# A change to a kernel

A Trainium2 kernel in raw Bass. Each change is traced through the code before it is run; then its result is given, and at the end why.

## The inputs

From the reference program:

~~~python
D_MODEL = 1024
BATCH = 1
SEQ = 1024
DEPTH = 1
CTX_LEN = 256
GRID_W = 64
D_MIX = D_MODEL
RET_HEADS = 4
RET_DK = 64
RET_DV = 128
D_RET_QK = RET_HEADS * RET_DK
D_RET_V = RET_HEADS * RET_DV
FOURIER_GROUPS = 4
FOURIER_CH = 128
D_FOURIER = FOURIER_GROUPS * FOURIER_CH
D_IN = 2 * D_RET_QK + 3 * D_RET_V + D_FOURIER
D_FF = 2816
RET_CHUNK = 128
ROPE_BASE = 10000.0
N_MOD = 9
EPS = 1e-6
kernel_name = "hybrid_retention_fourier_macaron_dit_block"
_drawn_inputs = setup_inputs
def setup_inputs(seed: int = 0) -> dict:
    key = jax.random.key(seed)
    ks = jax.random.split(key, 18)
    f32 = jnp.float32
    nrm = lambda k, shape, s: (jax.random.normal(k, shape, f32) * s)
    gain = lambda k, shape: 1.0 + 0.02 * jax.random.normal(k, shape, f32)
    base_decay = jnp.log(1.0 - 2.0 ** (-5.0 - jnp.arange(RET_HEADS, dtype=f32)))
    ret_log_decay = base_decay[None, None, :] * (1.0 + 0.05 * jax.random.normal(ks[11], (DEPTH, 2, RET_HEADS), f32))
    return {
        "x": nrm(ks[0], (BATCH, SEQ, D_MODEL), 1.0),
        "c": nrm(ks[1], (BATCH, D_MODEL), 1.0),
        "ctx": nrm(ks[2], (BATCH, CTX_LEN, D_MODEL), 1.0),
        "c_ctx": nrm(ks[3], (D_MODEL,), 1.0),
        "w_mod": nrm(ks[4], (DEPTH, D_MODEL, N_MOD * D_MODEL), 0.5 * D_MODEL ** -0.5),
        "b_mod": nrm(ks[5], (DEPTH, N_MOD * D_MODEL), 0.02),
        "norm_ffn1": gain(ks[6], (DEPTH, D_MODEL)),
        "w13_ffn1": nrm(ks[7], (DEPTH, D_MODEL, 2 * D_FF), D_MODEL ** -0.5),
        "w2_ffn1": nrm(ks[8], (DEPTH, D_FF, D_MODEL), D_FF ** -0.5),
        "norm_mix": gain(ks[9], (DEPTH, D_MODEL)),
        "w_in": nrm(ks[10], (DEPTH, D_MODEL, D_IN), D_MODEL ** -0.5),
        "ret_log_decay": ret_log_decay,
        "w_out": nrm(ks[12], (DEPTH, D_MIX, D_MODEL), D_MIX ** -0.5),
        "norm_ffn2": gain(ks[13], (DEPTH, D_MODEL)),
        "w13_ffn2": nrm(ks[14], (DEPTH, D_MODEL, 2 * D_FF), D_MODEL ** -0.5),
        "w2_ffn2": nrm(ks[15], (DEPTH, D_FF, D_MODEL), D_FF ** -0.5),
        "norm_final": gain(ks[16], (D_MODEL,)),
    }
def setup_inputs(seed=0):
    import zlib
    import numpy as np
    out = dict(_drawn_inputs(seed))
    spreads = {}
    factors = {'norm_ffn1': 8.0, 'norm_mix': 32.967, 'norm_ffn2': 22.326, 'norm_final': 8.366}
    for name, (base, spread) in spreads.items():
        noise = np.random.default_rng([zlib.crc32(name.encode()), seed]).standard_normal(out[name].shape)
        drawn = base * np.exp(spread * noise) if base else spread * noise
        out[name] = __import__('jax').numpy.asarray(drawn.astype(out[name].dtype))
    for name, factor in factors.items():
        out[name] = (out[name] * factor).astype(out[name].dtype)
    return out
~~~

## The kernel

This version passes the check below. Parts that the changes do not touch are left out, as marked.

~~~python
from contextlib import ExitStack
import numpy as np
import concourse.bass as bass
from concourse import mybir
from concourse.alu_op_type import AluOpType as ALU
F32 = mybir.dt.float32
F32R = mybir.dt.float32r
ACT = mybir.ActivationFunctionType
P = 128
D = 1024
KT = D // P
SEQ, CTX = 1024, 256
# ... lines 13 to 16 left out
NMOD = 9
H, DK, DV = 4, 64, 128
FG, FC = 4, 128
CH = 128
NCH, NCC = SEQ // CH, CTX // CH
EPS = 1e-6
SLOTS = 3
UNIT = 1024
HALF = 512
NQ = SEQ // 4
UP_UNITS = 6
U_FFN1 = 0
U_MIX = U_FFN1 + UP_UNITS * GROUPS
MIX_GROUPS = (("fu", 4), ("kc", 0), ("vc", 1), ("qk", 0), ("v", 1), ("gf", 2), ("gb", 3))
U_DFT = U_MIX + 4 * len(MIX_GROUPS)
U_OUT = U_DFT + 4
# ... lines 33 to 38 stand in the diff
class Ffn:
    def __init__(self, tag, u0, chunks, gate, with_mods):
        self.tag, self.u0, self.chunks, self.gate, self.with_mods = tag, u0, chunks, gate, with_mods
        self.C = len(chunks)
        self.spans = ((0, 3, 2), (3, NMOD - 2, 1), (NMOD - 2, GROUPS - 1, 0)) if with_mods else ((0, GROUPS - 1, 0),)
class Norm:
    def __init__(self, tag, chunks, shift, scale, gain):
# ... lines 46 to 48 left out
        self.at = {x: n for n, x in enumerate(tiles)}
# ... lines 50 to 69 left out
ALL = LAT + ((1024, 256, 1),)
def slab_offset(nc, slab):
    return nc.lookup_mloc(slab.name).addr
def build(nc, t):
# ... lines 74 to 80 stand in the diff
                                           offset=base + 4 * offset)
        o = 0
        h_lat = place("h_lat", 0, o, shape=[KT, SEQ]); o += KT * SEQ
        O_HCTX = o
        h_ctx = place("h_ctx", 0, o, shape=[KT, CTX]); o += KT * CTX
# ... lines 86 to 91 stand in the diff
        O_R = o
        g_hi = place("g_hi", 0, o, F32R, [2, TOK]); o += 2 * TOK
        g_lo = place("g_lo", 0, o, F32R, [2, TOK]); o += 2 * TOK
        O_SCR = o
        silu_a = [place(f"silu_a{c}", 0, o + at, shape=[HALF // (1 + (c == 2))]) for c, at in enumerate((0, 512, 2048))]
        prod = [place(f"prod{c}", 0, o + at, shape=[HALF // (1 + (c == 2))]) for c, at in enumerate((1024, 1536, 2304))]
        mod_acc_ctx = place("mod_acc_ctx", 0, o + 2560, shape=[D]); o += 3584
        O_MS = o
        mod_stage = place("mod_stage", 0, o, shape=[2, UNIT]); o += 2 * UNIT
        def small(name, *shape):
            nonlocal o
            words = int(np.prod(shape))
# ... lines 104 to 110 stand in the diff
        atmp = small("atmp", KT, 2)
        ghalf = small("ghalf", 2, KT, 2)
        lg = small("lg", 2, H)
        pvec = small("pvec", 2)
        zeta = small("zeta", 2, H)
        dcs = small("dcs", H)
        stats = small("stats", 2 * H, 6)
        mv = small("mv", 2 * H, 2)
        rs = small("rs", 2 * H)
# ... lines 120 to 130 stand in the diff
        ab_out = place("ab_out", 0, O_R, shape=[4, UNIT])
        kc = place("kc", 0, O_R + 4096, shape=[NCC, H * DK])
        v = place("v", 0, O_R + 4608, shape=[NCH + NCC, HALF])
        ut = place("ut", 0, O_R + 4608, shape=[FG, SEQ])
        gbuf_a = place("gbuf_a", 0, O_R + 9728, shape=[2, HALF])
        gbuf_b = place("gbuf_b", 0, O_HCTX, shape=[4, HALF])
        q = O_X
        ret_hi = place("ret_hi", 0, q, F32R, [H, SEQ]); q += H * SEQ
        ret_lo = place("ret_lo", 0, q, F32R, [H, SEQ]); q += H * SEQ
# ... lines 140 to 147 left out
        kz = place("kz", 0, q, shape=[2, H, P]); q += 2048
        gin = place("gin", 0, q, shape=[2, 2, HALF]); q += 2048
        assert q <= O_X + 2 * KT * TOK
        qT = place("qT", 0, O_HCTX, shape=[H, CH])
# ... lines 152 to 168 stand in the diff
        stage_in = [sem(f"stage_in{i}") for i in range(SLOTS)]
        hi_done, lo_done, mix_unit = sem("hi_done"), sem("lo_done"), sem("mix_unit")
        mod_in = [sem(f"mod_in{i}") for i in range(2)]
        mod_mm, mod_ready = sem("mod_mm"), sem("mod_ready")
        gate_ready = sem("gate_ready")
        mod_chain = sem("mod_chain")
        ctx_in, x_in, small_in, cond_ready, ones_set = (sem(n) for n in ("ctx_in", "x_in", "small_in", "cond_ready", "ones_set"))
        pre_in = [sem(f"pre_in{i}") for i in range(4)]
        rope_in = sem("rope_in")
        dve_step, act_prep = sem("dve_step"), sem("act_prep")
        FFN = [Ffn("1", U_FFN1, ALL, 0, True), Ffn("2", U_FFN2, LAT, 1, False)]
        for f in FFN:
            f.up_done, f.silu_done, f.mult_done, f.ghi_done, f.glo_done, f.down_done, f.acc_done = (
                sem(n + f.tag) for n in ("up_done", "silu_done", "mult_done", "ghi_done", "glo_done", "down_done", "acc_done"))
# ... lines 183 to 189 stand in the diff
            n = Norm(tag, chunks, shift, scale, gain)
            squares, sums, scaled = SPOTS[tag]
            n.square = [place(f"square{j}_{tag}", 0, at, shape=[HALF]) for j, at in enumerate(squares)]
            n.total = [place(f"total{c}_{tag}", 0, at, shape=[chunks[c][1]]) for c, at in enumerate(sums)]
            n.scaled = [place(f"scaled{j}_{tag}", 0, at, shape=[HALF]) for j, at in enumerate(scaled)]
            n.sq, n.add, n.stat, n.var, n.root, n.rec, n.t, n.hi, n.lo = (
                sem(s + "_" + tag) for s in ("n_sq", "n_add", "n_stat", "n_var", "n_root", "n_rec", "n_t", "n_hi", "n_lo"))
            NORM[tag] = n
        mix_mm, mix_act, mix_dve = sem("mix_mm"), sem("mix_act"), sem("mix_dve")
        ab_spill = [sem(f"ab_spill{i}") for i in range(4)]
        gate_spill = [sem(f"gate_spill{i}") for i in range(6)]
        rope_done = sem("rope_done")
        mask_in, dm_exp, dm_done = sem("mask_in"), sem("dm_exp"), sem("dm_done")
        kz_done, u_mm, u_ev, rec_done = sem("kz_done"), sem("u_mm"), sem("u_ev"), sem("rec_done")
        qq_done, t_mm, t_act, t_dve = sem("qq_done"), sem("t_mm"), sem("t_act"), sem("t_dve")
        s_mm, p_done, o_mm, var_done, root_done, rs_done = (sem(n) for n in ("s_mm", "p_done", "o_mm", "var_done", "root_done", "rs_done"))
# ... lines 206 to 213 stand in the diff
        def h_of(m, chunk):
            start, n, which = chunk
            return h_ctx[:, m, :] if which else h_lat[:, m, start:start + n]
        outs = []
        for name, _ in MIX_GROUPS:
            if name == "fu":
                outs += [("fu", n, (n,), "ad"[n % 2 == 0]) for n in range(8)]
            elif name == "kc":
                outs += [("kc", n, (n,), "a") for n in range(NCC)]
            elif name == "vc":
# ... lines 224 to 230 left out
        for n, (kind, i, banks, who) in enumerate(outs):
            counts[who] += 1
            before = [last_in_bank[b] for b in banks if b in last_in_bank]
            order[kind, i] = (n + 1, who, counts[who], before)
# ... lines 235 to 240 stand in the diff
            pe.matmul(out, wl, xh, start=start, stop=False)
            pe.matmul(out, wh, xl, start=False, stop=False)
            return pe.matmul(out, wh, xh, start=False, stop=stop)
        @block.sync
        def _(sp):
            def unit(u, src, more=0):
                s = u % SLOTS
                sp.wait_ge(lo_done, more + (u - SLOTS + 1 + LO_BIAS))
                sp.dma_start(stage[:, s, :], src).then_inc(stage_in[s], 16)
            sp.dma_start(cond[:, :, :], t["cond"]).then_inc(small_in, 16)
            sp.dma_start(b_mod[:, :], t["b_mod"]).then_inc(small_in, 16)
            sp.dma_start(gains[:, :, :], t["gains"]).then_inc(small_in, 16)
            for dst, name in ((ident[:, :], "ident"), (chan[:, :], "chan"), (pvec[:, :], "pvec")):
                sp.dma_start(dst, t[name]).then_inc(small_in, 16)
            sp.dma_start(lg[:, :, :], t["lg"]).then_inc(small_in, 16)
            for m in range(0, KT, 2):
                sp.dma_start(h_lat[:, m:m + 2, :], t["x"][m:m + 2].rearrange("m p c -> p m c")).then_inc(x_in, 16)
            sp.dma_start(h_ctx[:, :, :], t["ctx"].rearrange("m p c -> p m c")).then_inc(ctx_in, 16)
# ... lines 259 to 261 left out
            def mod_row(group, k):
                sp.wait_ge(mod_chain, KT * group + (k + 1))
                sp.dma_start(mod_stage[:, k % 2, :], t["w_mod"][bass.ds(KT * group + k, 1)].rearrange("o p c -> (o p) c"))\
                    .then_inc(mod_in[k % 2], 16)
            def ffn_units(f, w13, w2):
                def body(i, other_rows, first_rows):
                    for u in range(UP_UNITS):
                        src = w13[bass.ds(4 * i + u, 1)] if u < 4 else w2[bass.ds(2 * i + (u - 4), 1)]
# ... lines 270 to 284 left out
                with sp.Fori(NMOD - 1, GROUPS) as i:
                    body(i, False, False)
            ffn_units(FFN[0], t["w13_1"], t["w2_1"])
            for g, (name, cols) in enumerate(MIX_GROUPS):
                for u in range(4):
                    unit(U_MIX + 4 * g + u, t["w_in"][cols, u])
                if g == 0:
                    sp.wait_ge(NORM["m"].lo, KT * 3)
                    sp.dma_start(rope[:, :, :, :], t["rope"]).then_inc(rope_in, 16)
            for u in range(3):
                unit(U_DFT + u, t["dft"][u])
            sp.wait_ge(mix_mm, len(outs))
# ... lines 297 to 320 stand in the diff
            for c in range(2):
                for m in range(KT):
                    sp.wait_ge(fin_done, c * KT + m + 1)
                    sp.dma_start(t["out"][m, :, c * HALF:(c + 1) * HALF], h_lat[:, m, c * HALF:(c + 1) * HALF]).then_inc(stored, 16)
            sp.wait_ge(stored, 16 * 2 * KT)
        @block.tensor
        def _(pe):
            def sum_partitions(n, c):
                size = n.chunks[c][1]
                pe.wait_ge(n.add, n.added[c])
# ... lines 331 to 333 left out
            def mod_tile(w, col):
                for k in range(KT):
                    mm = pe.matmul(col, w[:, k * P:(k + 1) * P], cond[:, k, :], start=(k == 0), stop=(k == KT - 1))
                return mm
            def ffn(f, n, behind):
                C = f.C
                def down(i, c, m):
                    start, size, _ = f.chunks[c]
                    s4, s5 = (ring(f.u0 + u) % SLOTS for u in (4, 5))
                    step = c * KT + m
# ... lines 344 to 346 left out
                    if step < C:
                        pe.wait_ge(f.silu_done, 2 * C * i + (C + step + 1))
                    elif step < 2 * C:
                        pe.wait_ge(f.mult_done, 2 * C * i + (step + 1))
                    else:
                        pe.wait_ge(f.acc_done, KT * C * i + (step + 1))
                    w = slice(m * P, (m + 1) * P)
                    for j, s in enumerate((s4, s5)):
                        mm = mm3(pe, ps[:, b, 0:size], w_hi[:, s, w], w_lo[:, s, w],
                                 g_hi[:, j, start:start + size], g_lo[:, j, start:start + size], j == 0, j == 1)
                    mm.then_inc(f.down_done, 1)
                def body(i, mod, last=False):
                    for u in range(4):
                        s = ring(f.u0 + u) % SLOTS
                        pe.wait_ge(lo_done, UP_UNITS * i + (f.u0 + u + 1 + LO_BIAS))
                        for c, (start, size, _) in enumerate(f.chunks):
# ... lines 363 to 369 left out
                            for k in range(KT):
                                if u == 0:
                                    pe.wait_ge(n.lo, KT * c + k + 1)
                                w = slice(k * P, (k + 1) * P)
                                mm = mm3(pe, ps[:, b, 0:size], w_hi[:, s, w], w_lo[:, s, w],
                                         x_hi[:, k, start:start + size], x_lo[:, k, start:start + size], k == 0, k == KT - 1)
                            mm.then_inc(f.up_done, 1)
                    if mod:
                        pe.wait_ge(mod_chain, KT * i + (KT + 2))
                        pe.wait_ge(mod_ready, i + 2)
                        for n_ in range(KT):
                            for which in range(mod):
                                acc = mod_acc_ctx if which else mod_acc_lat
                                mm = pe.matmul(ps[:, 6, 2 * n_ + which:2 * n_ + which + 1], acc[:, n_ * P:(n_ + 1) * P],
                                               ones[:, 0:1], start=True, stop=True)
                        mm.then_inc(mod_mm, 1)
# ... lines 386 to 401 left out
            for n in range(2 * KT):
                if n % 4 == 0:
                    pe.wait_ge(pre_in[n // 4], 16)
                mm = mod_tile(mod_pre[:, n, :], ps[:, 4 + n // KT, 2 * (n % KT):2 * (n % KT) + 2])
# ... lines 406 to 416 left out
            for g, (name, _) in enumerate(MIX_GROUPS):
                for u in range(4):
# ... lines 419 to 421 left out
                    for kk in range(2):
# ... lines 423 to 430 left out
                        for n in range(n_out):
# ... lines 432 to 434 left out
                            if name == "fu":
                                fg, c = n // 2, n % 2
                                w = slice(w0 + fg * FC, w0 + (fg + 1) * FC)
                                mm = mm3(pe, ps[:, n, :], w_hi[:, s, w], w_lo[:, s, w],
                                         x_hi[:, k, c * HALF:(c + 1) * HALF], x_lo[:, k, c * HALF:(c + 1) * HALF], k == 0, k == KT - 1)
                            else:
# ... lines 441 to 443 left out
                                mm = mm3(pe, ps[:, bank, 0:w.stop - w.start], x_hi[:, k, tok], x_lo[:, k, tok],
                                         w_hi[:, s, w], w_lo[:, s, w], k == 0, k == KT - 1)
                            if k == KT - 1:
                                mm.then_inc(mix_mm, 1)
                    if u < 3:
                        mm.then_inc(mix_unit, 1)
                if name == "vc":
# ... lines 451 to 453 left out
                    for n in range(NCH):
                        banks_free("ab", n)
                        for fg in range(FG):
                            mm = pe.matmul(ps[:, 4 + 2 * (n % 2) + fg // 2, (fg % 2) * 2 * FC:(fg % 2 + 1) * 2 * FC],
                                           ut[:, fg, n * P:(n + 1) * P], chan[:, :], start=True, stop=True)
                        mm.then_inc(mix_mm, 1)
            pe.wait_ge(mix_act, MIX_A)
            pe.wait_ge(mix_dve, MIX_D)
            for n, st in enumerate(STATES):
# ... lines 463 to 465 left out
                for hd in range(H):
                    mm = pe.matmul(ps[:, 4 + n % 2, hd * DV:(hd + 1) * DV], kz[:, n % 2, hd, :],
                                   v[:, (NCH + st) if st < NCC else st - NCC, hd * DV:(hd + 1) * DV], start=True, stop=True)
                mm.then_inc(u_mm, 1)
            def turn(i):
# ... lines 471 to 475 left out
                for hd in range(H):
                    mm = pe.transpose(ps[0:DK, 1, hd * CH:(hd + 1) * CH], qk[:, i, (H + hd) * DK:(H + hd + 1) * DK], ident[:, :])
                mm.then_inc(t_mm, 1)
            def turn_y(i):
                pe.wait_ge(y_done, i + 1)
                if i:
                    pe.wait_ge(ylo_done, i)
                for hd in range(H):
                    mm = pe.transpose(ps[:, 3, hd * DV:(hd + 1) * DV], y[:, i % 2, hd, :], ident[:, :])
                mm.then_inc(y_mm, 1)
            pe.wait_ge(rope_done, NCH)
            turn(0)
            for i in range(NCH):
# ... lines 489 to 491 left out
                for hd in range(H):
                    mm = pe.matmul(ps[:, 2, hd * CH:(hd + 1) * CH], kT[0:DK, hd, :], qT[0:DK, hd, :], start=True, stop=True)
                mm.then_inc(s_mm, 1)
# ... lines 495 to 497 left out
                pe.wait_ge(t_dve, i + 1)
                if i >= 2:
                    pe.wait_ge(on_done, i - 1)
                elif i == 0:
                    pe.wait_ge(rec_done, NCH)
                for d in range(2):
                    rows = slice(d * DK, (d + 1) * DK)
                    prev = 1 + (i if d == 0 else NCH - 1 - i)
                    for hd in range(H):
                        o_ = ps[:, 4 + 2 * (i % 2) + d, hd * DV:(hd + 1) * DV]
                        pe.matmul(o_, pr[:, d, hd, :], v[:, i, hd * DV:(hd + 1) * DV], start=True, stop=False)
                        mm = pe.matmul(o_, qxT[rows, i % 2, hd, :], ust[rows, prev, hd * DV:(hd + 1) * DV], start=False, stop=True)
# ... lines 510 to 532 stand in the diff
                pe.wait_ge(lo_done, U + 1 + LO_BIAS)
                for c in range(2):
                    n = 2 * m + c
                    if n >= 4:
# ... lines 537 to 556 stand in the diff
                else:
                    r = n.add_at[c, m]
                    if r >= 2:
                        act.wait_ge(n.add, r - 1)
                    dst = n.square[r % 2][:, 0:n.chunks[c][1]]
                act.activation(dst, h_of(m, n.chunks[c]), ACT.Square).then_inc(n.sq, 1)
# ... lines 563 to 565 left out
            def normed_hi(n, c, m):
                if n.shift is None:
# ... lines 568 to 571 left out
                act.activation(x_hi[:, m, start:start + size], n.scaled[q % 3][:, 0:size], ACT.Identity,
                               bias=mods[:, n.shift, m, which:which + 1]).then_inc(n.hi, 1)
# ... lines 574 to 635 left out
            def copy_out(kind, i):
                mm, who, _, _ = order[kind, i]
# ... lines 638 to 646 left out
                elif kind == "ab":
# ... lines 648 to 652 left out
                    act.dma_start(ab_dram[i], ab_out[:, i % 4, :]).then_inc(ab_spill[i % 4], 16)
                elif kind == "qk":
                    if i == 1:
                        for n in range(4):
                            act.wait_ge(ab_spill[n], 32)
                    act.activation(qk[:, i, 0:H * DK], ps[:, i, 0:H * DK], ACT.Copy)
                    act.activation(qk[:, i, H * DK:HALF], ps[:, i, H * DK:HALF], ACT.Copy, scale=DK ** -0.5).then_inc(mix_act, 1)
                elif kind == "v":
                    act.activation(v[:, i, :], ps[:, i, :], ACT.Copy).then_inc(mix_act, 1)
# ... lines 662 to 684 left out
            for n, st in enumerate(STATES):
# ... lines 686 to 689 left out
                act.activation(ust[DK:P, bw, :], ps[DK:P, 4 + n % 2, :], ACT.Copy).then_inc(u_ev, 1)
# ... lines 691 to 701 left out
            def turned(i):
                act.wait_ge(t_mm, i + 1)
                if i:
                    act.wait_ge(t_dve, i)
                act.activation(qT[:, :, :], ps[:, 0, :].rearrange("p (h c) -> p h c", h=H), ACT.Copy).then_inc(q_turned, 1)
                act.activation(kT[0:DK, :, :], ps[0:DK, 1, :].rearrange("p (h c) -> p h c", h=H), ACT.Copy).then_inc(t_act, 1)
            def normalise(i):
                act.wait_ge(var_done, i + 1)
                act.activation(rs[:, :], rs[:, :], ACT.Sqrt).then_inc(root_done, 1)
                act.wait_ge(rs_done, i + 1)
                if i >= 2:
                    act.wait_ge(y_done, i - 1)
                for d in range(2):
                    for hd in range(H):
                        n = d * H + hd
                        a = act.activation(on[:, i % 2, d, hd, :], ps[:, 4 + 2 * (i % 2) + d, hd * DV:(hd + 1) * DV], ACT.Identity,
                                           scale=rs[:, n:n + 1], bias=nmr[:, n:n + 1])
                a.then_inc(on_done, 1)
            def y_hi(i):
                act.wait_ge(y_mm, i + 1)
# ... lines 722 to 749 stand in the diff
                hi(U_OUT + m + 3)
                for c in range(2):
                    act.wait_ge(out_acc, 2 * m + c + 1)
                    square(n, c, m)
# ... lines 754 to 756 left out
                for m in range(KT):
                    normed_hi(n, c, m)
            ffn(FFN[1], NORM["f"])
# ... lines 760 to 770 stand in the diff
                    return
                r = n.add_at[c, m]
                pool.wait_ge(n.sq, n.at[c, m] + 1)
                if r:
                    pool.wait_ge(n.add, r)
                pool.tensor_tensor(n.total[c][:, :], n.total[c][:, :], n.square[r % 2][:, 0:n.chunks[c][1]], ALU.add).then_inc(n.add, 1)
            def ffn(f, behind):
                end = f.u0 + UP_UNITS * GROUPS == U_END
                with pool.Fori(0, GROUPS - 1) as i:
                    for u in range(UP_UNITS):
                        lo(f.u0 + u + SLOTS, i)
# ... lines 782 to 792 left out
            for u in range(SLOTS):
                lo(u)
            ffn(FFN[0], NORM["m"])
            for u in range(U_MIX + SLOTS, U_DFT):
                lo(u)
            def gate(i):
                pool.wait_ge(on_done, i + 1)
                pool.wait_ge(gate_in[i % 2], 16 * (i // 2 + 1))
                o2 = on[:, i % 2, :, :, :].rearrange("p d h c -> p d (h c)")
                pool.tensor_tensor(o2, o2, gin[:, i % 2, :, :], ALU.mult).then_inc(gated, 1)
                pool.wait_ge(gated, i + 1)
# ... lines 804 to 820 stand in the diff
                    add_square(NORM["b"], c, m)
            ffn(FFN[1], NORM["f"])
        @block.vector
        def _(dve):
            steps = [0]
            def step(ins):
                steps[0] += 1
                ins.then_inc(dve_step, 1)
                dve.wait_ge(dve_step, steps[0])
# ... lines 830 to 839 left out
            def rsqrt(n, c):
                dve.wait_ge(n.stat, c + 1)
                r = n.total[c][:, :]
                dve.tensor_scalar(r, ps[:, 7 - c % 2, 0:n.chunks[c][1]], 1.0 / D, EPS, ALU.mult, ALU.add).then_inc(n.var, 1)
                dve.wait_ge(n.root, c + 1)
                dve.reciprocal(r, r).then_inc(n.rec, 1)
            def normed_lo(n, q):
                c, m = divmod(q, KT)
                start, size, which = n.chunks[c]
                dve.wait_ge(n.hi, q + 1)
                x = slice(start, start + size)
                dve.scalar_tensor_tensor(x_lo[:, m, x], n.scaled[q % 3][:, 0:size], mods[:, n.shift, m, which:which + 1],
                                         x_hi[:, m, x].bitcast(F32), ALU.add, ALU.subtract).then_inc(n.lo, 1)
            def normed(n, c, m):
# ... lines 854 to 861 left out
                if q >= 3:
                    dve.wait_ge(n.lo, q - 2)
# ... lines 864 to 871 left out
            def ffn(f, behind):
                C = f.C
                def mod_rows(i, k, mod):
# ... lines 875 to 877 left out
                    for which in range(mod):
                        acc = mod_acc_ctx if which else mod_acc_lat
                        w = mod_stage[:, k % 2, :]
                        s_ = cond[:, k, which:which + 1]
# ... lines 882 to 962 left out
            def copy_out(kind, i):
                mm, who, _, _ = order[kind, i]
# ... lines 965 to 1004 left out
            def state(j):
                if j:
                    dve.wait_ge(rec_done, j)
# ... lines 1008 to 1010 left out
                a.then_inc(rec_done, 1)
            def twice(i):
                if i:
                    dve.wait_ge(t_mm, i)
# ... lines 1015 to 1033 left out
            def turned(i):
                dve.wait_ge(q_turned, i + 1)
                if i >= 2:
                    dve.wait_ge(o_mm, i - 1)
                dve.tensor_tensor(qxT[:, i % 2, :, :], qT[:, :, :], xiT[:, :, :], ALU.mult)\
                    .then_inc(t_dve, 1)
            def decayed(i):
                dve.wait_ge(s_mm, i + 1)
                if i:
                    dve.wait_ge(o_mm, i)
                for d in range(2):
                    a = dve.tensor_tensor(pr[:, d, :, :], ps[:, 2, :].rearrange("p (h c) -> p h c", h=H), dm[:, d, :, :], ALU.mult)
                a.then_inc(p_done, 1)
            def moments(i):
                dve.wait_ge(o_mm, i + 1)
                if i:
                    dve.wait_ge(on_done, i)
                for n in range(2 * H):
                    a = dve.bn_stats(stats[:, n, :], ps[:, 4 + 2 * (i % 2) + n // H, (n % H) * DV:(n % H + 1) * DV])
                step(a)
                for n in range(2 * H):
                    a = dve.bn_aggr(mv[:, n, :], stats[:, n, :])
                step(a)
                dve.tensor_scalar(rs[:, :], mv[:, :, 1], EPS, None, ALU.add).then_inc(var_done, 1)
                dve.wait_ge(root_done, i + 1)
                step(dve.reciprocal(rs[:, :], rs[:, :]))
                dve.scalar_tensor_tensor(nmr[:, :], mv[:, :, 0], -1.0, rs[:, :], ALU.mult, ALU.mult).then_inc(rs_done, 1)
            def y_lo(i):
                dve.wait_ge(yhi_done, i + 1)
                cc = slice(i * CH, (i + 1) * CH)
                dve.tensor_tensor(ret_lo[:, :, cc], ps[:, 3, :].rearrange("p (h c) -> p h c", h=H), ret_hi[:, :, cc].bitcast(F32), ALU.subtract)\
                    .then_inc(ylo_done, 1)
            dve.wait_ge(dm_done, 2)
# ... lines 1067 to 1076 stand in the diff
                if i < NCH - 2:
# ... lines 1078 to 1107 stand in the diff
                    n = 2 * m + c
                    dve.wait_ge(out_mm, n + 1)
                    hh = h_lat[:, m, c * HALF:(c + 1) * HALF]
                    dve.scalar_tensor_tensor(hh, ps[:, n % 4, :], mods[:, 5, m, 0:1], hh, ALU.mult, ALU.add).then_inc(out_acc, 1)
# ... lines 1112 to 1119 left out
def constants():
# ... lines 1121 to 1132 left out
    chan = np.concatenate([np.cos(a), np.sin(a)], 1) / np.sqrt(SEQ * FC)
# ... lines 1134 to 1136 left out
    dft = np.stack([np.cos(a), -np.sin(a)], 0).reshape(2, 2, P, 4 * NQ).transpose(1, 0, 2, 3).reshape(4, P, 4 * NQ)
# ... lines 1138 to 1176 left out
~~~

## The check

Each version is built for the chip and then run in the instruction-level simulator with its race detector on. The run must end, and the outputs must be finite and agree with the reference within bounds. A version can fail by a data race, a semaphore race, a deadlock, NaN or inf, wrong values, a read of memory that it has not written, or a refusal by the build. The simulator fills memory that was never written with NaN and refuses most reads of bytes that still belong to an earlier tile.

## Change 1, to the kernel above

~~~diff
--- before.py
+++ after.py
@@ -33,6 +33,9 @@
 U_FFN2 = U_OUT + KT
 U_END = U_FFN2 + UP_UNITS * GROUPS
 STATES = tuple(range(NCC)) + tuple(NCC + c for j in range(NCH // 2) for c in (j, NCH - 1 - j))
+WORDS = 53208
+BRANCHES = (0, 2, 1, 3)
+FOUR_BANKS = (0, 1, 2, 4)
 LO_BIAS = SLOTS
 def ring(u):
     return u if u < U_DFT else u - 4
@@ -74,7 +77,7 @@
     ctx = ExitStack()
     with ctx:
         sem = lambda name: ctx.enter_context(nc.semaphore(name))
-        slab = ctx.enter_context(nc.sbuf_tensor("slab", [P, 53000], F32))
+        slab = ctx.enter_context(nc.sbuf_tensor("slab", [P, WORDS], F32))
         base = slab_offset(nc, slab)
         def place(name, words, offset, dtype=F32, shape=None):
             return nc.alloc_sbuf_tensor_at(name, [P, words] if shape is None else [P, *shape], dtype,
@@ -86,6 +89,7 @@
         O_X = o
         x_hi = place("x_hi", 0, o, F32R, [KT, TOK]); o += KT * TOK
         x_lo = place("x_lo", 0, o, F32R, [KT, TOK]); o += KT * TOK
+        O_W = o
         w_hi = place("w_hi", 0, o, F32R, [SLOTS, UNIT]); o += SLOTS * UNIT
         w_lo = place("w_lo", 0, o, F32R, [SLOTS, UNIT]); o += SLOTS * UNIT
         stage = place("stage", 0, o, shape=[SLOTS, UNIT]); o += SLOTS * UNIT
@@ -104,7 +108,6 @@
             x = place(name, 0, o, shape=list(shape)); o += words + (-words) % 8
             return x
         mods = small("mods", NMOD, KT, 2)
-        b_mod = small("b_mod", NMOD * KT)
         gains = small("gains", 4, KT)
         cond = small("cond", KT, 2)
         acol = small("acol", 3, KT, 2)
@@ -120,11 +123,13 @@
         nmr = small("nmr", 2 * H)
         ones = small("ones", P)
         ident = small("ident", P)
-        chan = small("chan", 2 * FC)
         O_ROPE = o
         rope = small("rope", NCH, 2, DK // 2)
         rtmp = small("rtmp", 2, 2 * H, DK // 2)
-        assert o <= 53000, o
+        O_LAST = o
+        chan = small("chan", 2 * FC)
+        b_mod = small("b_mod", NMOD * KT)
+        assert max(o, O_LAST + 512) <= WORDS, o
         mod_acc_lat = place("mod_acc_lat", 0, O_ROPE, shape=[D])
         mod_pre = place("mod_pre", 0, O_X, shape=[2 * KT, UNIT])
         qk = place("qk", 0, O_R, shape=[NCH, HALF])
@@ -152,17 +157,21 @@
         kT = place("kT", 0, O_HCTX + 512, shape=[H, CH])
         y = place("y", 0, O_HCTX + 1024, shape=[2, H, DV])
         dm = place("dm", 0, O_R + 9728, shape=[2, H, CH])
+        df_hi = place("df_hi", 0, O_W, F32R, [4, UNIT])
+        df_lo01 = place("df_lo01", 0, O_W + 4096, F32R, [2, UNIT])
+        df_lo23 = place("df_lo23", 0, O_R, F32R, [2, UNIT])
+        df_lo = [(df_lo01 if u < 2 else df_lo23)[:, u % 2, :] for u in range(4)]
         q = O_TMP
-        df_hi = place("df_hi", 0, q, F32R, [4, UNIT]); q += 4096
-        df_lo = place("df_lo", 0, q, F32R, [4, UNIT]); q += 4096
         z_hi = place("z_hi", 0, q, F32R, [4, 2, 2, FC]); q += 2048
         z_lo = place("z_lo", 0, q, F32R, [4, 2, 2, FC]); q += 2048
+        abuf = [place("abuf0", 0, O_R + 2048, shape=[4, 2, 2, FC]), place("abuf1", 0, q, shape=[4, 2, 2, FC])]; q += 2048
+        out_hi = place("out_hi", 0, q, F32R, [SLOTS, UNIT]); q += SLOTS * UNIT
+        out_lo = place("out_lo", 0, q, F32R, [SLOTS, UNIT]); q += SLOTS * UNIT
         assert q <= O_X + 2 * KT * TOK
-        four_hi = place("four_hi", 0, O_R, F32R, [FG, SEQ])
-        four_lo = place("four_lo", 0, O_R + 4096, F32R, [FG, SEQ])
-        abuf = place("abuf", 0, O_R + 8192, shape=[4, 2, 2, FC])
-        zf = place("zf", 0, O_HCTX, shape=[4, 2, 2, FC])
-        ebuf = place("ebuf", 0, O_ROPE, shape=[2, 2, 2, FC])
+        four_hi = place("four_hi", 0, O_R + 4096, F32R, [FG, SEQ])
+        four_lo = [place(f"four_lo{fg}", 0, at, F32R, [SEQ]) for fg, at in enumerate((O_R + 8192, O_R + 9216, O_HCTX, O_HCTX + 1024))]
+        ebuf = [[place(f"ebuf{n}{j}", 0, at, shape=[2, 2, FC]) for j, at in enumerate(ats)]
+                for n, ats in enumerate(((O_ROPE, O_ROPE + 512), (O_R + 10240, O_LAST)))]
         ps = ctx.enter_context(nc.psum_tensor("ps", [P, 8, HALF], F32))
         ab_dram = nc.dram_tensor("ab_dram", (NCH, P, UNIT), F32).ap()
         gate_dram = nc.dram_tensor("gate_dram", (NCH, P, 2, HALF), F32).ap()
@@ -183,7 +192,7 @@
         O_G = O_R
         SPOTS = {"a": ((O_G, O_G + 512), (O_G + 1024, O_G + 1536, O_G + 2048), (O_G + 2304, O_G + 2816, O_G + 3328)),
                  "m": ((O_SCR + 2560, O_SCR + 3072), (O_MS, O_MS + 512, O_MS + 1024), (O_MS + 1280, O_ROPE, O_ROPE + 512)),
-                 "b": ((O_HCTX, O_HCTX + 512), (O_MS, O_MS + 512), (O_MS + 1024, O_HCTX + 1024, O_HCTX + 1536)),
+                 "b": ((O_G, O_G + 512), (O_G + 1024, O_G + 1536), (O_G + 2048, O_G + 2560, O_G + 3072)),
                  "f": ((O_HCTX, O_HCTX + 512), (O_MS, O_MS + 512), (O_MS + 1024, O_HCTX + 1024, O_HCTX + 1536))}
         NORM = {}
         for tag, chunks, shift, scale, gain in (("a", ALL, 0, 1, 0), ("m", ALL, 3, 4, 1), ("b", LAT, 6, 7, 2), ("f", LAT, None, None, 3)):
@@ -206,8 +215,9 @@
         xi_done, gated, q_turned = sem("xi_done"), sem("gated"), sem("q_turned")
         on_done, y_done, y_mm, yhi_done, ylo_done = (sem(n) for n in ("on_done", "y_done", "y_mm", "yhi_done", "ylo_done"))
         gate_in = [sem(f"gate_in{i}") for i in range(2)]
-        ab_in, z_done, zhi_done, zlo_done, f_mm, fhi_done, flo_done = (
-            sem(n) for n in ("ab_in", "z_done", "zhi_done", "zlo_done", "f_mm", "fhi_done", "flo_done"))
+        ab_in = [sem(f"ab_in{i}") for i in range(2)]
+        z_done, zhi_done, zlo_done, f_mm, fhi_done, flo_done = (
+            sem(n) for n in ("z_done", "zhi_done", "zlo_done", "f_mm", "fhi_done", "flo_done"))
         out_mm, out_acc = sem("out_mm"), sem("out_acc")
         fin_done, stored = sem("fin_done"), sem("stored")
         block = ctx.enter_context(nc.Block())
@@ -235,6 +245,16 @@
             for b in banks:
                 last_in_bank[b] = (who, counts[who])
         MIX_A, MIX_D = counts["a"], counts["d"]
+        def halves(u):
+            if U_DFT <= u < U_OUT:
+                return df_hi[:, u - U_DFT, :], df_lo[u - U_DFT]
+            s_ = ring(u) % SLOTS
+            if U_OUT <= u < U_FFN2:
+                return out_hi[:, s_, :], out_lo[:, s_, :]
+            return w_hi[:, s_, :], w_lo[:, s_, :]
+        def z_of(n):
+            fg, j = divmod(n, 4)
+            return abuf[fg % 2][:, j, :, :, :] if j < 2 else ebuf[fg % 2][j - 2][:, :, :, :]
         def wait_copied(e, who, count):
             e.wait_ge(mix_act if who == "a" else mix_dve, count)
         def mm3(pe, out, wh, wl, xh, xl, start, stop):
@@ -297,24 +317,30 @@
             sp.dma_start(masks[:, :], t["masks"]).then_inc(mask_in, 16)
             for n in range(6):
                 sp.wait_ge(gate_spill[n], 16 * len(range(n, 2 * NCH, 6)))
+            def group_in(fg):
+                if fg == 0:
+                    for n in range(4):
+                        sp.wait_ge(ab_spill[n], 16 * 2)
+                    sp.wait_ge(t_mm, NCH)
+                elif fg == 1:
+                    sp.wait_ge(o_mm, NCH)
+                    sp.wait_ge(t_dve, NCH)
+                else:
+                    sp.wait_ge(z_done, 4 * (fg - 1))
+                    sp.wait_ge(zlo_done, 4 * (fg - 2) + 2)
+                sp.dma_start(abuf[fg % 2][:, :, :, :, :].rearrange("p j t a c -> p (j t) (a c)"),
+                             ab_dram[:, :, fg * 2 * FC:(fg + 1) * 2 * FC].rearrange("t p c -> p t c")).then_inc(ab_in[fg % 2], 16)
             for i in range(NCH):
+                if i == NCH - 1:
+                    group_in(0)
                 if i >= 2:
                     sp.wait_ge(y_done, i - 1)
                 sp.dma_start(gin[:, i % 2, :, :], gate_dram[i]).then_inc(gate_in[i % 2], 16)
-            unit(U_DFT + 3, t["dft"][3])
-            for n in range(4):
-                sp.wait_ge(ab_spill[n], 16 * 2)
-            for g in range(FG):
-                if g == 0:
-                    sp.wait_ge(y_mm, NCH)
-                    sp.wait_ge(ylo_done, NCH)
-                else:
-                    sp.wait_ge(z_done, g)
-                sp.dma_start(abuf[:, :, :, :, :].rearrange("p j t a c -> p (j t) (a c)"),
-                             ab_dram[:, :, g * 2 * FC:(g + 1) * 2 * FC].rearrange("t p c -> p t c")).then_inc(ab_in, 16)
-                if g == 0:
-                    for u in range(3):
-                        unit(U_OUT + u, t["w_out"][u])
+                if i == 3:
+                    unit(U_DFT + 3, t["dft"][3])
+            for n in range(3):
+                group_in(n + 1)
+                unit(U_OUT + n, t["w_out"][n])
             for u in range(3, KT):
                 unit(U_OUT + u, t["w_out"][u])
             ffn_units(FFN[1], t["w13_2"], t["w2_2"])
@@ -510,23 +536,22 @@
                 mm.then_inc(o_mm, 1)
                 if i >= 2:
                     turn_y(i - 2)
-            turn_y(NCH - 2)
-            turn_y(NCH - 1)
             pe.wait_ge(lo_done, U_DFT + 4 + LO_BIAS)
+            pe.wait_ge(on_done, NCH - 1)
+            for n in range(4 * FG):
+                s = BRANCHES[n % 4]
+                pe.wait_ge(zlo_done, n + 1)
+                if n >= 4:
+                    pe.wait_ge(flo_done, n - 3)
+                for ta in range(4):
+                    w = z_hi[:, n % 4, ta // 2, ta % 2, :], z_lo[:, n % 4, ta // 2, ta % 2, :]
+                    cols = slice(s * NQ, (s + 1) * NQ)
+                    mm = mm3(pe, ps[:, FOUR_BANKS[n % 4], 0:NQ], *w, df_hi[:, ta, cols], df_lo[ta][:, cols], ta == 0, ta == 3)
+                mm.then_inc(f_mm, 1)
+                if n in (1, 5):
+                    turn_y(NCH - 2 + n // 4)
+            pe.wait_ge(flo_done, 4 * FG)
             pe.wait_ge(ylo_done, NCH)
-            for fg in range(FG):
-                pe.wait_ge(zlo_done, fg + 1)
-                for s in range(4):
-                    n = 4 * fg + s
-                    if n >= 8:
-                        pe.wait_ge(flo_done, n - 7)
-                    b = n % 8
-                    for ta in range(4):
-                        w = z_hi[:, s, ta // 2, ta % 2, :], z_lo[:, s, ta // 2, ta % 2, :]
-                        cols = slice(s * NQ, (s + 1) * NQ)
-                        mm = mm3(pe, ps[:, b, 0:NQ], *w, df_hi[:, ta, cols], df_lo[:, ta, cols], ta == 0, ta == 3)
-                    mm.then_inc(f_mm, 1)
-            pe.wait_ge(flo_done, 4 * FG)
             for m in range(KT):
                 U = U_OUT + m
                 s = ring(U) % SLOTS
@@ -537,20 +562,20 @@
                         pe.wait_ge(out_acc, n - 3)
                     cols = slice(c * HALF, (c + 1) * HALF)
                     for k in range(KT):
-                        xh, xl = (ret_hi[:, k, cols], ret_lo[:, k, cols]) if k < H else (four_hi[:, k - H, cols], four_lo[:, k - H, cols])
+                        xh, xl = (ret_hi[:, k, cols], ret_lo[:, k, cols]) if k < H else (four_hi[:, k - H, cols], four_lo[k - H][:, cols])
                         w = slice(k * P, (k + 1) * P)
-                        mm = mm3(pe, ps[:, n % 4, :], w_hi[:, s, w], w_lo[:, s, w], xh, xl, k == 0, k == KT - 1)
+                        mm = mm3(pe, ps[:, n % 4, :], out_hi[:, s, w], out_lo[:, s, w], xh, xl, k == 0, k == KT - 1)
                     mm.then_inc(out_mm, 1)
             for c in range(2):
                 sum_partitions(NORM["b"], c)
             ffn(FFN[1], NORM["b"], NORM["f"])
         @block.scalar
         def _(act):
-            def hi(u, i=None, dst=None):
+            def hi(u, i=None):
                 s = u % SLOTS
                 landed = 16 * (u // SLOTS + 1)
                 act.wait_ge(stage_in[s], landed if i is None else i * (16 * UP_UNITS // SLOTS) + landed)
-                act.activation(w_hi[:, ring(u) % SLOTS, :] if dst is None else dst, stage[:, s, :], ACT.Copy).then_inc(hi_done, 1)
+                act.activation(halves(u)[0], stage[:, s, :], ACT.Copy).then_inc(hi_done, 1)
             def square(n, c, m):
                 if m == 0:
                     dst = n.total[c][:, :]
@@ -722,28 +747,34 @@
                 act.activation(ret_hi[:, :, i * CH:(i + 1) * CH], ps[:, 3, :].rearrange("p (h c) -> p h c", h=H), ACT.Copy)\
                     .then_inc(yhi_done, 1)
             turned(0)
-            for i in range(NCH + 2):
+            for i in range(NCH):
                 if i < NCH - 1:
                     turned(i + 1)
-                if 1 <= i <= NCH:
+                if i >= 1:
                     normalise(i - 1)
                 if i >= 2:
                     y_hi(i - 2)
-            act.wait_ge(ylo_done, NCH)
-            act.wait_ge(rec_done, NCH)
-            for u in range(4):
-                hi(U_DFT + u, dst=df_hi[:, u, :])
-            for u in range(3):
-                hi(U_OUT + u)
-            for fg in range(FG):
-                act.wait_ge(z_done, fg + 1)
-                if fg:
-                    act.wait_ge(f_mm, 4 * fg)
-                act.activation(z_hi[:, :, :, :, :], zf[:, :, :, :, :], ACT.Copy).then_inc(zhi_done, 1)
-                for s in range(4):
-                    n = 4 * fg + s
-                    act.wait_ge(f_mm, n + 1)
-                    act.activation(four_hi[:, fg, s:SEQ:4], ps[:, n % 8, 0:NQ], ACT.Copy).then_inc(fhi_done, 1)
+                if i < 4:
+                    hi(U_DFT + i)
+            def z_hi_of(n):
+                act.wait_ge(z_done, n + 1)
+                if n >= 4:
+                    act.wait_ge(f_mm, n - 3)
+                else:
+                    act.wait_ge(o_mm, NCH)
+                act.activation(z_hi[:, n % 4, :, :, :], z_of(n), ACT.Copy).then_inc(zhi_done, 1)
+            for n in range(4):
+                z_hi_of(n)
+            normalise(NCH - 1)
+            for n in range(4 * FG):
+                act.wait_ge(f_mm, n + 1)
+                act.activation(four_hi[:, n // 4, BRANCHES[n % 4]:SEQ:4], ps[:, FOUR_BANKS[n % 4], 0:NQ], ACT.Copy).then_inc(fhi_done, 1)
+                if n < 4 * (FG - 1):
+                    z_hi_of(n + 4)
+                if n in (1, 5):
+                    y_hi(NCH - 2 + n // 4)
+                if n in (6, 8, 10):
+                    hi(U_OUT + (n - 6) // 2)
             n = NORM["b"]
             for m in range(KT):
                 act.wait_ge(out_mm, 2 * m + 2)
@@ -760,11 +791,10 @@
         @block.gpsimd
         def _(pool):
             pool.memset(ones[:, :], 1.0).then_inc(ones_set, 1)
-            def lo(u, i=None, dst=None, src=None):
+            def lo(u, i=None):
                 s = u % SLOTS
                 pool.wait_ge(hi_done, u + 1 if i is None else UP_UNITS * i + (u + 1))
-                r = ring(u)
-                a, b = (w_hi[:, r % SLOTS, :], w_lo[:, r % SLOTS, :]) if dst is None else (src, dst)
+                a, b = halves(u)
                 pool.tensor_tensor(b, stage[:, s, :], a.bitcast(F32), ALU.subtract).then_inc(lo_done, 1)
             def add_square(n, c, m):
                 if m == 0:
@@ -804,17 +834,22 @@
                 if i >= 2:
                     pool.wait_ge(y_mm, i - 1)
                 pool.tensor_tensor(y[:, i % 2, :, :], on[:, i % 2, 0, :, :], on[:, i % 2, 1, :, :], ALU.add).then_inc(y_done, 1)
-            for i in range(NCH):
+            for i in range(NCH - 1):
                 gate(i)
-            for u in range(4):
-                lo(U_DFT + u, dst=df_lo[:, u, :], src=df_hi[:, u, :])
-            for u in range(3):
-                lo(U_OUT + u)
-            for fg in range(FG):
-                pool.wait_ge(zhi_done, fg + 1)
-                pool.tensor_tensor(z_lo[:, :, :, :, :].rearrange("p a b c d -> p (a b c d)"),
-                                   zf[:, :, :, :, :].rearrange("p a b c d -> p (a b c d)"),
-                                   z_hi[:, :, :, :, :].bitcast(F32).rearrange("p a b c d -> p (a b c d)"), ALU.subtract).then_inc(zlo_done, 1)
+                if i < 2:
+                    lo(U_DFT + i)
+                elif i == 5:
+                    pool.wait_ge(t_mm, NCH)
+                    lo(U_DFT + 2)
+                    lo(U_DFT + 3)
+            for n in range(4 * FG):
+                pool.wait_ge(zhi_done, n + 1)
+                pool.tensor_tensor(z_lo[:, n % 4, :, :, :], z_of(n), z_hi[:, n % 4, :, :, :].bitcast(F32), ALU.subtract)\
+                    .then_inc(zlo_done, 1)
+                if n == 3:
+                    gate(NCH - 1)
+                if n in (11, 13, 15):
+                    lo(U_OUT + (n - 11) // 2)
             for m in range(KT):
                 lo(U_OUT + m + 3)
                 for c in range(2):
@@ -1067,10 +1102,9 @@
             dve.wait_ge(xi_done, 2 * H)
             turned(0)
             twice(1)
-            for i in range(NCH + 3):
-                if i < NCH:
-                    decayed(i)
-                if 1 <= i <= NCH:
+            for i in range(NCH):
+                decayed(i)
+                if i >= 1:
                     moments(i - 1)
                 if i < NCH - 1:
                     turned(i + 1)
@@ -1078,30 +1112,36 @@
                     twice(i + 2)
                 if i >= 3:
                     y_lo(i - 3)
+            y_lo(NCH - 3)
             def butterflies(fg):
-                dve.wait_ge(ab_in, 16 * (fg + 1))
-                x02, x13 = abuf[:, 0:2, :, :, :].rearrange("p j t a c -> p (j t a c)"), abuf[:, 2:4, :, :, :].rearrange("p j t a c -> p (j t a c)")
-                step(dve.tensor_tensor(ebuf[:, :, :, :, :].rearrange("p j t a c -> p (j t a c)"), x02, x13, ALU.add))
-                step(dve.tensor_tensor(x13, x02, x13, ALU.subtract))
-                if fg:
-                    dve.wait_ge(zlo_done, fg)
-                e0, e1, d0, d1 = ebuf[:, 0, :, :, :], ebuf[:, 1, :, :, :], abuf[:, 2, :, :, :], abuf[:, 3, :, :, :]
-                flat = lambda a: a.rearrange("p t a c -> p (t a c)")
-                dve.tensor_tensor(flat(zf[:, 0, :, :, :]), flat(e0), flat(e1), ALU.add)
-                dve.tensor_tensor(flat(zf[:, 2, :, :, :]), flat(e0), flat(e1), ALU.subtract)
-                dve.tensor_tensor(zf[:, 1, :, 0, :], d0[:, :, 0, :], d1[:, :, 1, :], ALU.subtract)
-                dve.tensor_tensor(zf[:, 1, :, 1, :], d0[:, :, 1, :], d1[:, :, 0, :], ALU.add)
-                dve.tensor_tensor(zf[:, 3, :, 0, :], d0[:, :, 0, :], d1[:, :, 1, :], ALU.add)
-                dve.tensor_tensor(zf[:, 3, :, 1, :], d0[:, :, 1, :], d1[:, :, 0, :], ALU.subtract).then_inc(z_done, 1)
+                x, e = [abuf[fg % 2][:, j, :, :, :] for j in range(4)], [eb[:, :, :, :] for eb in ebuf[fg % 2]]
+                dve.wait_ge(ab_in[fg % 2], 16 * (fg // 2 + 1))
+                if fg >= 2:
+                    dve.wait_ge(zlo_done, 4 * (fg - 1))
+                for j in range(2):
+                    dve.tensor_tensor(e[j], x[j], x[2 + j], ALU.add)
+                for j in range(2):
+                    a = dve.tensor_tensor(x[2 + j], x[j], x[2 + j], ALU.subtract)
+                step(a)
+                dve.tensor_tensor(x[0], e[0], e[1], ALU.add).then_inc(z_done, 1)
+                dve.tensor_tensor(x[1], e[0], e[1], ALU.subtract).then_inc(z_done, 1)
+                dve.wait_ge(z_done, 4 * fg + 2)
+                d0, d1 = x[2], x[3]
+                dve.tensor_tensor(e[0][:, :, 0, :], d0[:, :, 0, :], d1[:, :, 1, :], ALU.subtract)
+                dve.tensor_tensor(e[0][:, :, 1, :], d0[:, :, 1, :], d1[:, :, 0, :], ALU.add).then_inc(z_done, 1)
+                dve.tensor_tensor(e[1][:, :, 0, :], d0[:, :, 0, :], d1[:, :, 1, :], ALU.add)
+                dve.tensor_tensor(e[1][:, :, 1, :], d0[:, :, 1, :], d1[:, :, 0, :], ALU.subtract).then_inc(z_done, 1)
             butterflies(0)
-            for fg in range(FG):
-                if fg < FG - 1:
+            moments(NCH - 1)
+            for n in range(4 * FG):
+                fg, s = n // 4, BRANCHES[n % 4]
+                if n % 4 == 0 and fg < FG - 1:
                     butterflies(fg + 1)
-                for s in range(4):
-                    n = 4 * fg + s
-                    dve.wait_ge(fhi_done, n + 1)
-                    dve.tensor_tensor(four_lo[:, fg, s:SEQ:4], ps[:, n % 8, 0:NQ], four_hi[:, fg, s:SEQ:4].bitcast(F32), ALU.subtract)\
-                        .then_inc(flo_done, 1)
+                dve.wait_ge(fhi_done, n + 1)
+                dve.tensor_tensor(four_lo[fg][:, s:SEQ:4], ps[:, FOUR_BANKS[n % 4], 0:NQ], four_hi[:, fg, s:SEQ:4].bitcast(F32), ALU.subtract)\
+                    .then_inc(flo_done, 1)
+                if n in (1, 5):
+                    y_lo(NCH - 2 + n // 4)
             step(dve.tensor_scalar(ghalf[:, 1, :, 0:1], mods[:, 8, :, 0:1], 0.5, None, ALU.mult))
             for m in range(KT):
                 for c in range(2):
~~~

### Trace

1. Hunks in order.
 - Constants: `WORDS`, `BRANCHES`, `FOUR_BANKS`; the slab grows from 53000 to 53208 words.
 - `O_W` is named; `b_mod` and `chan` move to `O_LAST`.
 - `df_hi` and `df_lo01` go onto the `w` slots, `df_lo23` onto `O_R`. `abuf` becomes two buffers, `out_hi`/`out_lo` are new, `four_*` and `ebuf` move, `zf` disappears.
 - Norm "b" spots move to `O_G`; `ab_in` becomes two semaphores; `halves` and `z_of` are new.
 - SP: `group_in`, with DFT unit 3 inside the gate loop.
 - PE: DFT groups per branch on banks 0, 1, 2, 4, with the last two `turn_y` interleaved; the out matmuls read `out_*`.
 - ACT, Pool and DVE: shorter retention loops, tails interleaved with the DFT.

2. Space. Take `TOK` = 1280, as `O_X`'s bound and `ALL` imply. `O_HCTX` = 8192, `O_X` = 10240, `O_W` = 30720, `stage` ends at 39936 = `O_R`, `O_SCR` = 45056, `O_MS` = 48640, smalls start at 50688. The smalls before `O_ROPE` add 656 words (144+32+16+48+16+32+8+8+8+8+48+16+8+8+128+128), so `O_ROPE` = 51344 and `O_LAST` = 52368. `chan` and `b_mod` end at 52696; `O_LAST + 512` = 52880, below 53208. The slab is 212832 bytes per partition against 208 KiB = 212992, which the Trainium skill gives as about what is usable after the descriptor scratch. Almost nothing remains. Whether another allocation needs more is not printed, so a small risk stays.

3. Overlays. `df_hi` covers `O_W`..+4096 (`w_hi` and `w_lo` slot 0), `df_lo01` +4096..+6144 (`w_lo` slots 1 and 2). `df_lo23` covers `qk` 0..3 and `abuf0` covers `qk` 4..7. `four_hi` is `O_R`+4096..8192, `four_lo0`/`1` reach +10240, `ebuf10` is +10240..10752, and `four_lo2`/`3` fill the `h_ctx` area. The temporaries take 2048·3 + 3072·2 = 12288 words, the same total as before, so the assert still holds.

4. May ACT write `df_hi[0]` at i=0? It comes after `turned(0)`, which waits `t_mm` 1. PE matmuls complete in program order, so every mix matmul has left the `w` slots, and those had waited `lo_done`. The same chain covers `df_hi[3]` over `w_lo` slot 0 and Pool's `df_lo01`.

5. Pool's `lo(U_DFT + 2)` writes over `qk` behind `pool.wait_ge(t_mm, NCH)`. Could that wait stall at i=5? Six gates are then done, so `y_done` = 6. PE reaches turn(7) needing only earlier steps: `turn_y(3)` needs `y_done` 4, and the `on_done` waits need at most 4 from normalise(3), which ACT can finish since it waits `y_done` 2. No cycle. The body of `turn` is partly left out.

6. Staging. SP at i=3 waits `y_done` 2, then unit DFT+3 wants `lo(U_DFT)`, which Pool runs between gate(0) and gate(1). ACT's `hi(U_DFT + 3)` at i=3 needs only that DMA. Units OUT+0, 1, 2 want lo(DFT+1), (DFT+2), (DFT+3), all issued by Pool's i=5. Stage slots and `landed` are unchanged.

7. Retention tail. DVE's loop leaves moments 0..6 and y_lo 0..4, then y_lo(5), which needs y_hi(5) (ACT i=7) and turn_y(5) (PE i=7). `butterflies(0)` needs `ab_in[0]` 16, from SP i=7 after `t_mm` 8. ACT's `z_hi_of(0..3)` need `z_done` 4, then normalise(7) meets moments(7). Pool reaches gate(7) after n=3 with `zhi_done` 4; it needs `on_done` 8, `y_mm` 6 and the fourth use of slot 1 of `gin`, 64. All arrive.

8. PE, first trips. n=0 waits `on_done` 7 and `zlo_done` 1. n=1 is followed by turn_y(6): `y_done` 7, `ylo_done` 6, both ready. n=4 needs `zlo_done` 5, which follows gate(7), and `flo_done` 1. After n=5, turn_y(7) needs `y_done` 8 and `ylo_done` 7; y_lo(6) sits at DVE n=1 behind y_hi(6) at ACT n=1. The chain closes. The last trip, n=15, needs `flo_done` 12 and `zlo_done` 16. Pool at n=11 wants `hi_done` for OUT+0, which ACT made at n=6.

9. Banks. The Trainium skill says two engines on one bank and quadrant at once raise an error. DFT banks are 0, 1, 2 and 4. Retention step 7 leaves results in 6 and 7, which DVE and ACT still read; no DFT group touches those. Bank 4 held step 6, released by `pe.wait_ge(on_done, NCH - 1)`. Bank 3 stays with y. Bank 2 was read by decayed(7) before the o matmuls; banks 0 and 1 by turned(7), whose wait for kT lies in left-out lines. Reuse within the DFT waits `flo_done` n-3, and DVE reads a bank only after `fhi_done`. The out loop over banks 0..3 waits `flo_done` 16 and `ylo_done` 8.

10. Arithmetic of the butterflies. e0 = x0+x2, e1 = x1+x3, d0 = x0-x2, d1 = x1-x3, then `step(a)`. The skill warns that DVE read-after-write needs a semaphore; that step supplies it, as the last instruction. x[0] = e0+e1 is branch 0 and x[1] = e0-e1 is branch 2. `dve.wait_ge(z_done, 4 * fg + 2)` stands before e is overwritten with branches 1 and 3. `BRANCHES` = (0, 2, 1, 3) matches `z_of` and the columns used by PE, ACT and DVE.

11. Can a buffer be refilled early? For fg=2 the DMA waits `z_done` 4 and `zlo_done` 2: d0/d1 are read, z0 and z2 consumed. DVE waits `zlo_done` 4 before writing `ebuf[0]`. For fg=3 the values are 8, 6 and 8. `z_hi` slot n%4 waits `f_mm` n-3, and `z_lo` follows through `zhi_done`. `ab_in[0]` reaches 32 only after group 0 was consumed, so no wait mixes increments.

12. Region `O_TMP`, whose earlier tenants are mostly left out. `z_hi` waits `o_mm` 8; `abuf1` waits `o_mm` 8 and `t_dve` 8, which would free ust, qxT and xiT. `out_hi` is first written at ACT n=6, after y_hi(7) waited `y_mm` 8, so gate(7) has finished with `on` and `gin`. Were `on` under `z_hi` or `abuf1`, it would break; the printed lines do not show that.

13. Other new places. `ebuf11` covers `chan` and `b_mod`, both finished long before. `dm` is last read by decayed(7), and DVE waits `o_mm` 8 in moments(7) before `butterflies(1)` writes `ebuf10`. `four_lo2` lies on qT/kT, written from n=8, and `four_lo3` on `y`, after turn_y(7). Norm "b" ends at `O_G`+3584, below `four_hi` at +4096, and covers only dead `df_lo23`/`abuf0`. `g_hi` then reuses it: PE's u=0 trip waits all `n.lo` of both chunks before u=1, as with norm "a", whose spots sit there too.

14. Out slots. `halves` and PE both use `ring(U) % SLOTS`. `hi(U_OUT + 3)` follows `out_mm` 2; `hi(U_OUT + 8)` is a FFN2 unit and goes to `w_hi`, where the DFT data is dead. Norm "b" writes x over `out_*` only after all 16 `out_mm`. Operands stay SBUF-only on Pool.

15. Weighing. No printed line fails. The riskiest new access is the `abuf1` load over the retention temporaries, closed by `sp.wait_ge(o_mm, NCH)` with `sp.wait_ge(t_dve, NCH)`. Remaining doubt lies in the hidden layout and the thin margin. The forecast is that the version passes.

Verdict before the run: it passes the check (chance of passing: 82 in 100).

### Result

The version passed the check.

## Why change 1 passed

A near version failed with a data race:

~~~text
RaceCondition: Single-core race (core 0)
WRITE(total1_b_147) without proper synchronization with prior op READ(four_lo1_121) which is PE instruction #6607, but this WRITE is only synchronized with PE instructions through #6590.
Prior Instruction I-4931 :  PE Matmult out=[dt.float32@ps_set+1024:[[4096, 128], [1, 512]]] in=[dt.float32r@four_lo1_121_set:[[1024, 128], [1, 512]], dt.float32r@out_hi_117_set+2688:[[3072, 128], [1, 128]]] start_tensor_calc=False stop_tensor_calc=False tile_size=(128, 128) tile_position=(0, 0) 
[cut]
~~~

From that version to this one:

~~~diff
--- before.py
+++ after.py
@@ -193,5 +193,5 @@
         SPOTS = {"a": ((O_G, O_G + 512), (O_G + 1024, O_G + 1536, O_G + 2048), (O_G + 2304, O_G + 2816, O_G + 3328)),
                  "m": ((O_SCR + 2560, O_SCR + 3072), (O_MS, O_MS + 512, O_MS + 1024), (O_MS + 1280, O_ROPE, O_ROPE + 512)),
-                 "b": ((O_HCTX, O_HCTX + 512), (O_MS, O_MS + 512), (O_MS + 1024, O_HCTX + 1024, O_HCTX + 1536)),
+                 "b": ((O_G, O_G + 512), (O_G + 1024, O_G + 1536), (O_G + 2048, O_G + 2560, O_G + 3072)),
                  "f": ((O_HCTX, O_HCTX + 512), (O_MS, O_MS + 512), (O_MS + 1024, O_HCTX + 1024, O_HCTX + 1536))}
         NORM = {}
~~~

The easiest place to break was the norm "b" scratch, because ACT starts squaring while PE still runs the out projection. For m=0 ACT waits `out_mm` 2 and `out_acc`, yet PE reads `four_lo` until `out_mm` 16.

The change places `four_lo` at `O_R + 8192`, `O_R + 9216`, `O_HCTX` and `O_HCTX + 1024`. With `O_R` 39936 and `O_MS` 48640, the near version's `total1_b` at `O_MS + 512` is word 49152, which is `O_R + 9216`, the start of `four_lo1`. The message names this pair. The matmul's output offset 1024 is bank 2, which serves n=2, 6, 10 and 14. It is number 6607, 17 after #6590, and the second matmul of k=5 is the 17th of a trip; with #6590 as the end of the trips that `out_mm` 2 covers, this is n=2: m=1, c=0, reading the first 512 columns, exactly those words. The same near layout also put `total0_b` on the second half of `four_lo0`, and the squares on `four_lo2` (not run to a report).

This version uses `"b": ((O_G, O_G + 512), ...)`, ending at `O_G` + 3584, below `four_hi` at +4096. Only `df_lo23` and `abuf0` lie there, and `out_mm` 2 implies that every DFT matmul and split before it is finished.

In the kernel before the change, the old spots lay over `zf` and `abuf`, already dead by then. The rule comes from the code and the message: scratch written during a loop must miss what that loop still reads.

The trace in hindsight. The forecast was right. Step 13 decided it: "Norm "b" ends at `O_G`+3584, below `four_hi` at +4096, and covers only dead `df_lo23`/`abuf0`". It did not quote `act.wait_ge(out_mm, 2 * m + 2)`, which proves them dead, and step 15 ranked `abuf1` as riskier. The recount gives 656 small words and 12288 temporary words, as stated.

Step 2 (other allocations), step 5 (the body of `turn`), step 9 (banks 0 and 1) and step 12 (`O_TMP` tenants) rested on left-out lines. The pass settles that the slab fits and that no race is detected in the simulator; it settles nothing about races on the chip.

To carry over. When a change moves an operand of a long matmul loop, compare its new words with every scratch buffer that another engine writes before the loop's last matmul, including scratch whose address comes from another base name such as `O_MS` against `O_R`.
